# A change to a kernel

A Trainium2 kernel in raw Bass. Each change is traced through the code before it is run; then its result is given, and at the end why.

## The inputs

From the reference program:

~~~python
D_MODEL = 1024
BATCH = 1
SEQ = 1024
DEPTH = 2
N_MIXERS = 3
EPS = 1e-6
D_FF = 4 * D_MODEL
MLSTM_HEADS = 4
MLSTM_DV = D_MODEL // MLSTM_HEADS
MLSTM_DQK = MLSTM_DV // 2
MLSTM_CHUNK = 128
GATE_SOFTCAP = 15.0
MLSTM_QK = MLSTM_HEADS * MLSTM_DQK
MLSTM_IN = 2 * MLSTM_QK + 2 * D_MODEL + 2 * MLSTM_HEADS
DIFF_HEADS = 8
DIFF_DH = D_MODEL // (2 * DIFF_HEADS)
DIFF_DV = 2 * DIFF_DH
Q_BLOCK = 128
ROPE_THETA = 10000.0
SSD_INNER = 2 * D_MODEL
SSD_HEADDIM = 64
SSD_HEADS = SSD_INNER // SSD_HEADDIM
SSD_GROUPS = 8
SSD_STATE = 128
SSD_CONV = 4
SSD_CHUNK = 128
SSD_BC = SSD_GROUPS * SSD_STATE
SSD_CONV_DIM = SSD_INNER + 2 * SSD_BC
SSD_IN = SSD_INNER + SSD_CONV_DIM + SSD_HEADS
kernel_name = 'hybrid_mlstm_diffattn_ssd_trunk'
~~~

The reference program's inputs, by name, type and shape:

~~~text
x: float32 [1, 1024, 1024]
ln_mix: float32 [2, 1024]
ln_mlp: float32 [2, 1024]
w_up: float32 [2, 1024, 4096]
w_down: float32 [2, 4096, 1024]
ln_f: float32 [1024]
mlstm_w_in: float32 [1, 1024, 3080]
mlstm_b_gate: float32 [1, 8]
mlstm_norm: float32 [1, 1024]
mlstm_w_out: float32 [1, 1024, 1024]
diff_w_in: float32 [1, 1024, 3072]
diff_lam: float32 [1, 4, 64]
diff_norm: float32 [1, 128]
diff_w_out: float32 [1, 1024, 1024]
ssd_w_in: float32 [0, 1024, 6176]
ssd_conv_w: float32 [0, 4, 4096]
ssd_conv_b: float32 [0, 4096]
ssd_dt_bias: float32 [0, 32]
ssd_A_log: float32 [0, 32]
ssd_D: float32 [0, 32]
ssd_norm: float32 [0, 2048]
ssd_w_out: float32 [0, 2048, 1024]
~~~

## The kernel

This version passes the check below. Parts that the changes do not touch are left out, as marked.

~~~python
import math
import concourse.bass as bass
from concourse import mybir
from contextlib import ExitStack
import numpy as np
D = 1024
S = 1024
P = 128
NT = D // P
HALF = S // 2
NB = S // P
DFF = 4 * D
MH = 4
MV = D // MH
MQ = MV // 2
AH = 8
# ... lines 17 to 19 left out
PIECE = 2
# ... lines 21 to 32 left out
MAP = [slice(0, 64), slice(64, 128)]
LAM_INIT = 0.8 - 0.6 * math.exp(-0.3 * 1)
def rope_constants():
    dh = D // (2 * AH)
    inv = (np.float32(10000.0) ** (-np.arange(0, dh, 2, dtype=np.float32) / np.float32(dh))).astype(np.float32)
    ang = np.arange(S, dtype=np.float32)[None, :] * inv[:, None]
# ... lines 39 to 43 left out
        self.engine, self.sem, self.base, self.n = engine, sem, 0, 0
# ... lines 45 to 59 left out
def trunk(nc, x, ln_mix, ln_mlp, w_up, w_down, ln_f, m_w_in, m_b, m_norm, m_w_out,
# ... lines 61 to 67 left out
    LATE = [MV // P, 1]
    EARLY = [NT - n for n in LATE]
    EARLY_AT = [[(1, 0), (1, 1), (2, 0), (2, 1), (3, 0), (3, 1), (4, 0), (4, 1), (5, 1), (6, 1)],
                [(1, 0), (1, 1), (2, 0), (2, 1), (3, 0), (3, 1), (4, 0), (4, 1), (5, 0), (5, 1), (6, 0), (7, 0)]]
# ... lines 72 to 78 stand in the diff
    def tokens(role):
        return 2 - role
    UNITS = 8
    STAGES = 7
    UP_A = ["a11", "a12u", "s", "s", "a21", "s", "a22u"]
    DOWN_A = ["a11", "s", "s", "a21", "s", "a22d", "a12d"]
# ... lines 85 to 119 left out
    def norm_at(e, half=1):
# ... lines 121 to 130 left out
    hspill = nc.dram_tensor("hspill", [P, NT, S], f32, kind="Internal").ap()
    xs = nc.dram_tensor("xs", [STAGES, P, 2, 4, HALF], f32, kind="Internal").ap()
    with ExitStack() as ctx:
        def sem(name):
            return ctx.enter_context(nc.semaphore(name))
        def sb(name, shape, dt=f32, stack=ctx):
            return stack.enter_context(nc.sbuf_tensor(name, shape, dt))
        with ExitStack() as s:
            sb("ahead", [P, LENT[0], S], stack=s)
            third = [sb("third_hi", [P, NT, P], f32r, stack=s), sb("third_lo", [P, NT, P], f32r, stack=s)]
        h = sb("h", [P, NT, S])
        rstd_bc = sb("rstd_bc", [P, 2, HALF])
        acc = sb("acc", [P, 2, HALF])
        with ExitStack() as s:
            a12d = sb("a12d", [P, 4, HALF], stack=s)
        relu = sb("relu", [P, 2, HALF])
        sq = sb("sq", [P, 2, HALF])
        ident = sb("ident", [P, P])
# ... lines 149 to 151 left out
        gains = sb("gains", [P, 6 * NT + 1])
# ... lines 153 to 181 left out
        with ExitStack() as s:
            m_next = sb("m_next", [P, 4, S], stack=s)
            m_cur = sb("m_cur", [P, 4, S], stack=s)
            mo = sb("mo", [P, 2, S], stack=s)
# ... lines 186 to 190 left out
            rows_hl = sb("rows_hl", [P, S], f32r, stack=s)
            sel = sb("sel", [P, 2, P], f32r, stack=s)
            selc = sb("selc", [P, 64], stack=s)
        with ExitStack() as s:
            q_hi = sb("q_hi", [P, 2, S], f32r, stack=s)
            q_lo = sb("q_lo", [P, 2, S], f32r, stack=s)
            swap = sb("swap", [P, 2, S], stack=s)
            cosb = sb("cosb", [P, S], stack=s)
            sinb = sb("sinb", [P, S], stack=s)
            a_next = sb("a_next", [P, 3, S], stack=s)
            k_st = sb("k_st", [P, 2, S], f32r, stack=s)
            ee = sb("ee", [P, 2, S], stack=s)
# ... lines 203 to 205 left out
        def y_parts(layer):
            def part(which):
                def at(d, half):
                    return b_ring[2][:, which, 2 * d + half] if d < IN_RING[layer] else piece(one[which], d, half)
                return at
            return part(0), part(1)
        a11 = sb("a11", [P, 4, HALF])
# ... lines 213 to 216 left out
        RAW = {"a11": a11, "a12u": a12u, "a12d": a12d, "a21": a21, "a22u": a22u, "a22d": a22d, "s": s_blk}
# ... lines 218 to 223 left out
            return t.rearrange("p (k n) c -> p k (n c)", n=2)
        def h_block(i, role, q):
            half = tokens(role)
# ... lines 227 to 233 stand in the diff
        mv_cur, mk_cur, mq_cur = m_cur[:, 0:2], m_cur[:, 2], m_cur[:, 3]
        kw, em, pm, qs = (cb[:, 2 * j:2 * j + 2] for j in range(4))
        hnf = flat(hn[:, :, :])
# ... lines 237 to 239 left out
        g_li, g_nb = hnf[0:MH, 0:S], hnf[0:MH, S:2 * S]
        g_m = m_cur[0:MH, 0]
        g_out = m_cur[:, 1]
        gain = gains[:, 0:5 * NT].rearrange("p (e t) -> p e t", t=NT)
        ROW = [0, 2, 1, 3, 4]
        mgain = gains[:, 5 * NT:6 * NT]
        gain_rows = relu[0:6 * NT + 1, 1, 0:P]
        vtok = relu[:, :, :].rearrange("p a b -> p (a b)").rearrange("p (n d) -> p n d", d=P)
        o8 = sq[:, :, :].rearrange("p a b -> p (a b)").rearrange("p (n d) -> p n d", d=P)
        dps = ctx.enter_context(nc.psum_tensor("dps", [P, 2, HALF], f32))
        aps = ctx.enter_context(nc.psum_tensor("aps", [P, 4, HALF], f32))
        mps = ctx.enter_context(nc.psum_tensor("mps", [P, 2, HALF], f32))
        def x_bank(q):
            return aps[:, 2 * q:2 * q + 2]
        def z_bank(q):
# ... lines 255 to 261 stand in the diff
        x_ld = [sem(f"x_ld{d}") for d in range(NT)]
        w_ld = [sem("w_ld0"), sem("w_ld1")]
        w_split = sem("w_split")
        first_hi, second_hi = sem("first_hi"), sem("second_hi")
        const_ok = sem("const_ok")
        half_done = sem("half_done")
# ... lines 268 to 271 left out
        raw_ld = {n: sem(f"{n}_ld") for n in ("a11", "a12u", "a12d", "a21", "a22u", "a22d")}
# ... lines 273 to 284 left out
        xt_done, xt_copied = sem("xt_done"), sem("xt_copied")
        x_copied = sem("x_copied")
        sq_ready, sq_added, sq_summed = sem("sq_ready"), sem("sq_added"), sem("sq_summed")
# ... lines 288 to 292 left out
        dve_chain, act_chain, pool_chain = sem("dve_chain"), sem("act_chain"), sem("pool_chain")
# ... lines 294 to 318 left out
        def _(sp):
            def load_panel(g, slot, src):
                if g is not None:
                    sp.wait_ge(w_split, g - 2)
                sp.dma_start(w_raw[:, slot], src).then_inc(w_ld[slot], 16)
# ... lines 324 to 332 left out
            for j in range(2):
                sp.dma_start(gbias[32 * j:32 * j + MH, 0:1],
                             m_b[0, MH * j:MH * (j + 1)].rearrange("(p t) -> p t", t=1)).then_inc(const_ld, 16)
            sp.dma_start(lam[:, :, :], a_lam[0].partition_broadcast(P)).then_inc(const_ld, 16)
# ... lines 337 to 347 left out
            def load_tables():
                sp.wait_ge(hs_done, half_stage(0, UNITS - 1, 4, 1))
                sp.dma_start(cosb[:, :], cos_t).then_inc(cs_ld, 16)
                sp.dma_start(sinb[:, :], sin_t).then_inc(cs_ld, 16)
# ... lines 352 to 442 left out
            def load_a(name, src):
                sp.dma_start(RAW[name][:, :, :], src).then_inc(raw_ld[name], 16)
# ... lines 445 to 456 left out
            def mlp_loads(layer):
                if layer == 0:
                    sp.wait_ge(y_out, 4 * MH)
                else:
                    sp.wait_ge(oy_out, 2 * AH)
# ... lines 462 to 522 left out
        def _(pool):
            nc.gpsimd.memset(w_raw[:, 0], 0.0).then_inc(const_ok, 1)
            nc.gpsimd.memset(ident[:, :], 0.0).then_inc(pool_chain, 1)
# ... lines 526 to 546 left out
            def split(g, slot, use, first=False, piece=NT, free=None, to=None):
# ... lines 548 to 551 left out
                cuts = [slice(t, t + piece) for t in range(0, NT, piece)]
# ... lines 553 to 567 left out
            def split_early(layer, start, end):
                hi, lo = y_parts(layer)
                if start > 0:
                    pool.wait_ge(half_done, 2 * G_OUT[layer])
                    if layer == 1:
                        pool.wait_ge(on_ready, AH - 1)
                elif layer == 0:
                    pool.wait_ge(p_ready, 8 * (MH - 1))
                else:
                    pool.wait_ge(rot_ready, 2 * AH)
                for t in range(start, end):
# ... lines 579 to 582 left out
                    for half in range(2):
                        cuts = [slice(c, c + PIECE * P) for c in range(0, HALF, PIECE * P)]
                        if layer == 1 and t >= BY_ACT:
                            pool.wait_ge(y_act_hi, 2 * (t - BY_ACT) + half + 1)
# ... lines 587 to 600 left out
            def rotate(hd, j):
                x, partner = a_next[:, j], swap[:, j]
                pool.wait_ge(swapped[j], 64 * hd + 64)
                cuts = [slice(c, c + PIECE * P) for c in range(0, S, PIECE * P)]
# ... lines 605 to 612 left out
            def rotate_first(j):
                x, partner = a_next[:, j], swap[:, j]
                for half in range(2):
                    pool.wait_ge([first_swapped, swapped][half][j], 64)
                    done = first_rot if half == 0 else pool_rot
                    cuts = [slice(c, c + PIECE * P) for c in range(half * HALF, (half + 1) * HALF, PIECE * P)]
# ... lines 619 to 637 left out
            def a_sums(layer, unit):
# ... lines 639 to 643 left out
                for q in range(2):
                    pool.wait_ge(a_ready, half_stage(layer, unit - 1, 4 if up else 5, q))
                    nc.gpsimd.tensor_tensor(half_of(s_blk, q), half_of(a21, q), half_of(RAW[a22], q),
                                            ALU.add).then_inc(a_added, 1)
                pool.wait_ge(raw_ld["a11"], loaded_at(layer, unit))
# ... lines 649 to 668 left out
            for layer in range(2):
# ... lines 670 to 685 left out
                if layer == 0:
                    elsewhere[0] += 4
                    pool.wait_ge(cs_ld, 32)
# ... lines 689 to 696 left out
        def _(pe):
# ... lines 698 to 732 left out
            def sum_squares(e, to=mps):
                pe.wait_ge(act_ready, 16 * (e + 1))
                sum_half(0, to)
                sum_half(1, to).then_inc(ss_done, 1)
# ... lines 737 to 768 left out
            UP_OUT = ["x", "z", "z", "x", "x", "z", "x"]
            DOWN_OUT = ["x", "z", "x", "x", "z", "x", "z"]
# ... lines 771 to 806 left out
            def half_product(layer, unit, s, q, hook=None, first=None):
# ... lines 808 to 810 left out
                to = (x_bank if (UP_OUT if up else DOWN_OUT)[s] == "x" else z_bank)(q)
# ... lines 812 to 844 left out
            def mlp(layer):
# ... lines 846 to 862 left out
                for unit in range(UNITS):
                    for s in range(STAGES):
# ... lines 865 to 867 left out
                        if unit == s == 0:
                            broadcast_rstd(e, mps)
# ... lines 870 to 885 left out
            def second_tiles(layer, half, start, end):
                g, (hi, lo) = G_OUT[layer] + 1, y_parts(layer)
                slot, to = g % 2, aps[:, SECOND[layer][half]]
                if half == start == 0:
                    pe.wait_ge(w_split, g)
                for k in range(start, end):
                    rh, rl = piece(hi, k, half), piece(lo, k, half)
                    nc.tensor.matmul(to, w_hi[:, slot, k], rh, start=(k == 0), stop=False)
                    nc.tensor.matmul(to, w_lo[:, slot, k], rh, start=False, stop=False)
                    last = nc.tensor.matmul(to, w_hi[:, slot, k], rl, start=False, stop=(k == NT - 1))
# ... lines 896 to 910 left out
            def sum_pair(p):
                pe.wait_ge(sq_added, p + 1)
                for j in range(NB):
                    first = p == 0 and j == 0
                    last = nc.tensor.matmul(mps[:, 0, j:j + 1], squares_of(2 * p)[:, j // 4, (j % 4) * P:(j % 4 + 1) * P],
                                            ones[:, 0:1], start=first, stop=True, skip_group_check=not first)
                last.then_inc(ss_done if p == NT // 2 - 1 else sq_summed, 1)
            pe.wait_ge(const_ok, 4)
            for s in range(NT + 2):
                if s < NT:
                    d, b = s, 2 * (s % 2)
                    if d >= 2:
                        pe.wait_ge(xt_copied, d - 1)
                        pe.wait_ge(x_copied, d - 1)
                    pe.wait_ge(x_ld[d], 16)
# ... lines 926 to 934 stand in the diff
                if s >= 2:
                    d, to, both = s - 2, slice(0, 32 + MH), slice(0, 96 + MH)
                    if d == 0:
                        pe.wait_ge(gate_split, 1)
                    for half in range(2):
                        pe.wait_ge(act_ready, 2 * d + half + 1)
                        rh, rl = (piece(v, d, half) for v in one)
                        if d > 0:
                            nc.tensor.matmul(dps[to, half], w_hi[:, 0, d, to], rl, start=False, stop=False)
                        last = nc.tensor.matmul(dps[both, half], w_hi[:, 0, d, both], rh, start=(d == 0),
                                                stop=(d == NT - 1))
                        if d == 0:
# ... lines 947 to 954 stand in the diff
                pe.wait_ge(gate_act, 2)
                for c in range(NB):
                    last = nc.tensor.transpose(aps[:, c // 4, (c % 4) * P:(c % 4 + 1) * P],
                                               g_out[:, c * P:(c + 1) * P], ident[:, :])
# ... lines 959 to 966 left out
            def mlstm_chunks(hd, inputs, feed, early=lambda s, half: None):
                keys, vals, queries = inputs
                pe.wait_ge(nm_ready, hd + 1)
                for s in range(NB + 1):
                    if s < NB:
                        c, n, b = s, 8 * hd + s, s % 2
                        tok = slice(c * P, (c + 1) * P)
# ... lines 974 to 976 left out
                        nc.tensor.transpose(aps[:, b, 0:P], keys[:, tok], ident[:, :])
                        for j in range(2):
                            nc.tensor.transpose(aps[:, b, (1 + j) * P:(2 + j) * P], vals[:, j, tok], ident[:, :])
# ... lines 980 to 982 left out
                    if s >= 1:
# ... lines 984 to 994 left out
                        if c < NB - 1:
                            last = nc.tensor.matmul(mps[:, 0, 0:MV + 1], kw[:, b], vt[:, b], start=True, stop=True)
# ... lines 997 to 999 left out
            def mlstm_core(hd, feed):
# ... lines 1001 to 1003 left out
                for j in range(2):
                    pe.wait_ge(hy_ready, 2 * hd + j + 1)
                    for c in range(NB):
                        last = nc.tensor.transpose(aps[:, 2 * j + c // 4, (c % 4) * P:(c % 4 + 1) * P],
                                                   hn[:, c, j * P:(j + 1) * P], ident[:, :])
# ... lines 1009 to 1020 left out
            def last_y(half, j, to):
# ... lines 1022 to 1048 left out
            def scores(hd, m, first=False):
# ... lines 1050 to 1053 left out
                for c in range(2):
# ... lines 1055 to 1057 left out
                    for o in range(0, w, HALF):
                        e = max(min(w, o + HALF), o + 2 * P)
                        to = aps[:, 2 * c + o // HALF, 0:e - o]
# ... lines 1061 to 1144 left out
            with pe.Fori(0, AH // 2 - 1) as i:
                for a in range(2):
                    one_head(i, a)
            one_head(AH // 2 - 1, 0, FEED_LAST, FEED_LAST_AT, last=True)
            def last_rows(half):
                pe.wait_ge(on_ready, AH + half)
                for n in range(4):
                    last = nc.tensor.transpose(aps[:, 1 + 2 * half, n * P:(n + 1) * P], o8[:, 4 * half + n], ident[:, :])
                last.then_inc(oy_done, 1)
            def last_fill(s, j):
                last = 2 * (8 * (AH - 1) + NB - 1)
# ... lines 1156 to 1162 left out
            attention_rest(AH - 1, lambda n: None, last_fill)
# ... lines 1164 to 1166 left out
            pe.wait_ge(exp_done, 2 * 8 * AH)
# ... lines 1168 to 1185 left out
            last_sums(acc[:, 1], first=True)
            pe.wait_ge(last_square, 2)
            last_sums(a11[:, 1]).then_inc(ss_done, 1)
# ... lines 1189 to 1191 left out
            for n in range(4, NB):
                out_block(n)
        @block.scalar
        def _(act):
# ... lines 1196 to 1202 stand in the diff
                act.dma_start(w_raw[:, 0, :, 32 * j:32 * j + MH],
                              m_w_in[0][:, gcol0 + MH * j:gcol0 + MH * (j + 1)]
                              .rearrange("(t p) n -> p t n", p=P)).then_inc(gate_ld, 16)
            act.wait_ge(const_ok, 2)
            nc.scalar.activation(small[:, 0, 1:2], ident[:, 0:1], ACT.Square)
            act.wait_ge(gain_ready, 1)
            def emit(e, d, half, n, ready, value):
                cut = slice(half * HALF, (half + 1) * HALF)
                act.wait_ge(ready, value)
                act.wait_ge(act_ready, n - 1)
                src = h[:, d, cut]
                last = nc.scalar.activation(sq[:, half], src, ACT.Square)
                if half == tokens(1):
                    last = nc.scalar.activation(b_ring[d // 4][:, 0, d % 4], src, ACT.Copy,
# ... lines 1217 to 1219 left out
            def second_high_part(layer):
# ... lines 1221 to 1223 left out
                nc.scalar.activation(w_hi[:, 0], w_raw[:, 0], ACT.Copy).then_inc(second_hi, 1)
            def split_y(layer, between=None):
                for half in range(2):
                    if half == 1 and between is not None:
                        between()
                    if layer == 0:
                        act.wait_ge(y_out, 4 * (MH - 1) + 2 * (half + 1))
                    else:
                        act.wait_ge(oy_out, 2 * (AH - 1) + half + 1)
                    for t in range(EARLY[layer], NT):
                        cut = slice(half * HALF, (half + 1) * HALF)
                        nc.scalar.activation(piece(one[0], t, half), h[:, t, cut], ACT.Copy).then_inc(ysplit, 1)
# ... lines 1236 to 1244 left out
            def a_split(layer, unit, j):
# ... lines 1246 to 1257 left out
                elif name == "a11":
                    act.wait_ge(raw_ld["a11"], loaded_at(layer, unit))
# ... lines 1260 to 1265 left out
                nc.scalar.activation(kt_view(A_HI[a % 3]), half_of(RAW[name], q), ACT.Copy).then_inc(a_hi, 1)
            def b_split(layer, unit, s, q):
# ... lines 1268 to 1272 left out
                to = tiles_of(b_ring[g % 3][:, 0], q)
# ... lines 1274 to 1288 left out
                else:
# ... lines 1290 to 1298 left out
                    src = [h11, h11, h11, h12, h22, h11, h21][s]
# ... lines 1300 to 1307 left out
            def copy_out(layer, unit, s, q):
                act.wait_ge(hs_done, half_stage(layer, unit, s, q))
                if s == 0:
                    nc.scalar.activation(tiles_of(h11, q), x_bank(q), ACT.Copy).then_inc(p1_read, 1)
                elif s == 2:
                    nc.scalar.activation(tiles_of(h22, q), z_bank(q), ACT.Copy).then_inc(p5_read, 1)
                elif s == 3:
                    nc.scalar.activation(tiles_of(h12, q), x_bank(q), ACT.Copy).then_inc(u2_read, 1)
# ... lines 1316 to 1322 left out
            def last_emit(layer, n):
# ... lines 1324 to 1334 left out
                if e == 4:
                    to = h[:, d, cut]
                else:
                    to = piece(one[0], d, half)
# ... lines 1339 to 1413 left out
            def first_high_part(n):
# ... lines 1415 to 1420 left out
                nc.scalar.activation(w_hi[:, g % 2], w_raw[:, g % 2], ACT.Copy).then_inc(first_hi, 1)
# ... lines 1422 to 1431 left out
            def out_half(n, j):
# ... lines 1433 to 1436 left out
                nc.scalar.activation(fout[:, n, j * HALF:(j + 1) * HALF], out_bank(n, j), ACT.Copy,
                                     scale=rstd[:, n:n + 1]).then_inc(f_out[j], 1)
            def last_square_of(n):
                act.wait_ge(last_add, n + 1)
                act.wait_ge(act_ready, 16 * 4 + 13 + n)
                nc.scalar.activation(a11[:, n], h[:, 2 + n, HALF:S], ACT.Square).then_inc(last_square, 1)
            def last_scale_of(n):
                nc.scalar.activation(h[:, 2 + n, HALF:S], h[:, 2 + n, HALF:S], ACT.Copy,
                                     scale=gain[:, ROW[4], 2 + n:3 + n]).then_inc(emit_hi, 1)
            def mlp(layer):
# ... lines 1447 to 1464 stand in the diff
            act.wait_ge(z_ready, 3)
            ch.link(nc.scalar.activation(g_ti, g_z[0:MH], ACT.Tanh, scale=1.0 / CAP, bias=gbias[0:MH, 1:2]))
            ch.link(nc.scalar.activation(g_tf, g_z[32:32 + MH], ACT.Tanh, scale=1.0 / CAP,
                                         bias=gbias[32:32 + MH, 1:2]))
            ch.link(nc.scalar.activation(g_ex, g_tf, ACT.Exp, scale=-CAP))
            nc.scalar.activation(g_nlf, g_ex, ACT.Ln, bias=1.0)
            nc.scalar.activation(g_li, g_ti, ACT.Copy, scale=CAP).then_inc(gate_act, 1)
# ... lines 1472 to 1477 left out
            nc.scalar.activation(rows_hl[32:32 + MH], rows[32:32 + MH], ACT.Copy)
            nc.scalar.activation(rows_hl[0:MH], g_m, ACT.Copy, scale=-1.0).then_inc(gate_act, 1)
            act.wait_ge(gates_ready, 1)
            def mlstm_core(hd):
# ... lines 1482 to 1485 left out
                for s in range(NB + 1):
                    if s < NB:
# ... lines 1488 to 1491 left out
                        if c < NB - 1:
                            nc.scalar.activation(kw[:, b], aps[:, b, 0:P], ACT.Copy, scale=cols[:, 2, c, ds(hd, 1)])
                        nc.scalar.activation(vt[:, b, 0:MV], aps[:, b, P:3 * P], ACT.Copy).then_inc(v_ready, 1)
# ... lines 1495 to 1498 left out
                    if s >= 1:
                        c, n, b = s - 1, 8 * hd + s - 1, (s - 1) % 2
                        act.wait_ge(n_done, n + 1)
                        nc.scalar.activation(hn[:, c], aps[:, 2 + b, 0:MV + 1], ACT.Copy)
                        nc.scalar.activation(flat(relu[:, :, :])[:, b * MV:(b + 1) * MV], aps[:, 2 + b, 0:MV], ACT.Square,
                                             scale=(0.5 / MV) ** 0.5, accum_out=small[:, 3, c:c + 1]).then_inc(num_out, 1)
            def mlstm_last():
# ... lines 1506 to 1515 left out
                for s in range(NB + 1):
                    if s < NB:
# ... lines 1518 to 1521 left out
                        if c < NB - 1:
                            nc.scalar.activation(kw[:, b], aps[:, b, 0:P], ACT.Copy, scale=cols[:, 2, c, hd:hd + 1])
                        nc.scalar.activation(vt[:, b, 0:MV], aps[:, b, P:3 * P], ACT.Copy).then_inc(v_ready, 1)
# ... lines 1525 to 1536 left out
            def last_sigmoid():
                act.wait_ge(evac, 2 * G_OUT[0])
                nc.scalar.activation(mo[:, 1, HALF:S], mo[:, 1, HALF:S], ACT.Sigmoid).then_inc(sig_ready, 1)
# ... lines 1540 to 1549 left out
            def split_q(hd, c):
                if c == 0:
                    act.wait_ge(rot_ready, 2 * hd + 1)
                nc.scalar.activation(q_hi[MAP[c], c], a_next[MAP[c], 0], ACT.Copy).then_inc(qk_hi, 1)
            def split_k(hd):
                act.wait_ge(rot_ready, 2 * hd + 2)
                for c in range(2):
                    nc.scalar.activation(k_st[MAP[c], c], a_next[MAP[c], 1], ACT.Copy).then_inc(qk_hi, 1)
# ... lines 1558 to 1566 left out
            def attention_start(hd):
                exponentials(hd, 0)
                act.wait_ge(vt_done, hd + 1)
                for j in range(2):
                    last = nc.scalar.activation(vtok[:, 4 * j:4 * j + 4],
                                                mps[:, j].rearrange("p (n d) -> p n d", d=P), ACT.Copy)
                last.then_inc(vt_ready, 1)
            def step(hd, s, more=False, follows=True):
                m, n = s - 1, 8 * hd + s - 1
                for t in range(BATCHES[m]):
# ... lines 1577 to 1581 left out
                    nc.scalar.activation(at[:, 3 * t:3 * t + k],
                                         mps[:, u % 2, 0:k * P].rearrange("p (n d) -> p n d", d=P),
                                         ACT.Copy).then_inc(t_out, 1)
# ... lines 1585 to 1593 left out
                nc.scalar.activation(o8[:, m], mps[:, 0, 3 * P:4 * P], ACT.Copy,
                                     scale=small[:, 11, m:m + 1])
                nc.scalar.activation(acc[:, m % 2, 0:P], mps[:, 0, 3 * P:4 * P], ACT.Square,
# ... lines 1597 to 1600 left out
            def early_highs(t):
                act.wait_ge(oy_out, 2 * (t + 1))
                if t < IN_RING[1]:
                    act.wait_ge(rot_ready, 2 * AH)
                else:
                    act.wait_ge(half_done, 2 * G_OUT[1])
                hi, _ = y_parts(1)
                for half in range(2):
                    nc.scalar.activation(piece(hi, t, half), h[:, t, half * HALF:(half + 1) * HALF],
                                         ACT.Copy).then_inc(y_act_hi, 1)
            def attention_core(hd, more, between=lambda: None, behind=lambda s: None):
                for s in range(2, NB + 1):
                    step(hd, s, more)
                    behind(s)
                if more:
                    between()
                    attention_start(hd + 1)
                    step(hd + 1, 1)
            for c in range(2):
                split_q(0, c)
            split_k(0)
            attention_start(0)
# ... lines 1623 to 1629 stand in the diff
            emissions(3, G_OUT[1])
            mlp(1)
            out_half(1, 1)
            last_square_of(0)
# ... lines 1634 to 1642 left out
        def _(dve):
            ch = Chain(dve, dve_chain)
            def emit(e, d, half, n):
                cut = slice(half * HALF, (half + 1) * HALF)
# ... lines 1647 to 1652 left out
                nc.vector.tensor_tensor(acc[:, half], acc[:, half], sq[:, half], ALU.add).then_inc(act_ready, 1)
# ... lines 1654 to 1658 left out
            def rsqrt_seed(v, y):
                ch.link(nc.vector.tensor_scalar(y.bitcast(i32), v.bitcast(i32), -0.5,
                                                float(0x5F3759DF - 0x400000 - 0x80000000), ALU.mult, ALU.add))
            def rsqrt_step(v, y, t):
                ch.link(nc.vector.tensor_tensor(t, v, y, ALU.mult))
                ch.link(nc.vector.tensor_tensor(t, t, y, ALU.mult))
                return nc.vector.scalar_tensor_tensor(y, t, -1.5, y, ALU.add, ALU.mult)
# ... lines 1666 to 1672 left out
            def norm(e, sums=mps):
                dve.wait_ge(ss_done, norm_at(e))
                v, t = scratch(sums[:, 0], 2 * NB)
                ch.link(nc.vector.tensor_scalar(v, sums[:, 0, 0:NB], 0.5 / D, 0.5 * EPS, ALU.mult, ALU.add))
# ... lines 1677 to 1681 left out
            def norm_half(e, half, sums):
                cut = slice(4 * half, 4 * half + 4)
                dve.wait_ge(ss_done, norm_at(e, half))
                v, t = scratch(sums[:, 0], 2 * NB, 4)
                ch.link(nc.vector.tensor_scalar(v, sums[:, 0, cut], 0.5 / D, 0.5 * EPS, ALU.mult, ALU.add))
# ... lines 1687 to 1694 left out
            def add_h(g, d, half, done=None, bank=None):
                cut = slice(half * HALF, (half + 1) * HALF)
                dve.wait_ge(half_done, 2 * g + half + 1 if done is None else done)
                nc.vector.tensor_tensor(h[:, d, cut], h[:, d, cut], dps[:, half] if bank is None else bank,
                                        ALU.add).then_inc(evac, 1)
# ... lines 1700 to 1742 left out
            def b_rest(layer, unit, s, q):
# ... lines 1744 to 1754 left out
                else:
                    src = (a22d if s == 4 else h21) if unit == 0 else [h11, h11, h11, h12, h22, h11, h21][s]
# ... lines 1757 to 1792 left out
            def early_sum(layer, unit, which, q):
# ... lines 1794 to 1802 left out
                elif which == "s3":
                    dve.wait_ge(raw_ld["a11"], loaded_at(layer, unit))
# ... lines 1805 to 1818 left out
            def up_add(layer, unit, s, q):
                dve.wait_ge(hs_done, half_stage(layer, unit, s, q))
                n = read_at(layer, unit, q)
                if s == 1:
                    dve.wait_ge(p1_read, n)
                    t = tiles_of(h11, q)
                    nc.vector.tensor_tensor(t, t, z_bank(q), ALU.add).then_inc(p2_read, 1)
                elif s == 4:
                    dve.wait_ge(p5_read, n)
                    t = tiles_of(h22, q)
                    nc.vector.tensor_tensor(t, t, x_bank(q), ALU.add).then_inc(u3_read, 1)
                elif s == 5:
                    dve.wait_ge(u2_read, n)
                    t = tiles_of(h12, q)
                    nc.vector.tensor_tensor(t, t, z_bank(q), ALU.add).then_inc(p3_read, 1)
# ... lines 1834 to 1851 left out
            def down_add(layer, unit, s, q):
# ... lines 1853 to 1855 left out
                src = (x_bank if s in (0, 2, 3, 5) else z_bank)(q)
                to = h_block(i, role, q)
                nc.vector.tensor_tensor(to, to, src, ALU.add).then_inc(read, 1)
# ... lines 1859 to 1861 left out
            def mlp_rstd(layer):
                dve.wait_ge(bc_done, norm_at(2 * layer + 1))
                ch.link(nc.vector.tensor_copy(rstd_bc[:, :, :], mps[:, 0:2]))
                nc.vector.memset(acc[:, :, :], 0.0).then_inc(bc_read, 1)
# ... lines 1866 to 1975 left out
            def last_emit(layer, n):
# ... lines 1977 to 1979 left out
                cut = slice(half * HALF, (half + 1) * HALF)
# ... lines 1981 to 1983 left out
                add = nc.vector.tensor_tensor(acc[:, half], acc[:, half], a11[:, n % 2], ALU.add)
                if e == 4:
                    add.then_inc(act_ready, 1)
# ... lines 1987 to 1996 left out
                for c in range(4):
                    up(layer, c)
                    down(layer, c)
# ... lines 2000 to 2013 stand in the diff
                    ch.link(nc.vector.tensor_copy(w_hi[:, 0, :, 0:64], w_raw[:, 0, :, 0:64]))
                    nc.vector.tensor_tensor(w_hi[:, 0, :, 64:96 + MH], w_raw[:, 0, :, used],
                                            w_hi[:, 0, :, used].bitcast(f32), ALU.subtract).then_inc(gate_split, 1)
                    dve.wait_ge(gain_ready, 1)
# ... lines 2018 to 2025 stand in the diff
                ch.link(nc.vector.tensor_copy(z, dps[0:32 + MH, half]))
                nc.vector.tensor_tensor(z, z, dps[64:96 + MH, half], ALU.add).then_inc(evac, 1)
            dve.wait_ge(evac, 2)
# ... lines 2029 to 2039 left out
            dve.wait_ge(const_ld, 16 * 3)
# ... lines 2041 to 2046 left out
            nc.vector.tensor_reduce(lamc[:, 2:4], pairs.rearrange("p (a b) -> p a b", a=2),
                                    AX.X, ALU.add).then_inc(lam_sums, 1)
            nc.vector.tensor_scalar(again[:, 0:1], gains[:, 6 * NT:6 * NT + 1], 1.0 - LAM_INIT, None, ALU.mult)
            nc.vector.memset(g_out, 0.0)
            nc.vector.memset(rows_hl[:, :].bitcast(f32), 0.0)
            nc.vector.tensor_tensor(selc[:, :], ident[:, 0:64], ident[:, 64:128], ALU.add)
# ... lines 2053 to 2056 left out
            chunk = [slice(c * P, (c + 1) * P) for c in range(NB)]
            for c in range(NB):
                last = nc.vector.tensor_tensor_scan(out=g_nb[:, chunk[c]], data0=g_nlf[:, chunk[c]],
                                                    data1=g_nlf[:, chunk[c]], initial=0.0,
                                                    op0=ALU.add, op1=ALU.max)
            ch.link(last)
            g_g = g_out[0:MH]
            ch.link(nc.vector.tensor_tensor(g_g, g_li, g_nb, ALU.add))
            mlstm_takes(0, 16, 24)
            for c in range(NB):
# ... lines 2067 to 2071 left out
                end = slice((c + 1) * P - 1, (c + 1) * P)
# ... lines 2073 to 2110 left out
            def mlstm_core(hd, feed):
# ... lines 2112 to 2116 left out
                for s in range(NB + 1):
# ... lines 2118 to 2128 left out
                    if s >= 1:
                        c, n, b = s - 1, 8 * hd + s - 1, (s - 1) % 2
                        dve.wait_ge(n_done, n + 1)
                        if c == 0:
                            nc.vector.tensor_copy(st[:, 1], mps[:, 0, 0:MV + 1]).then_inc(st_ready, 1)
                        elif c < NB - 1:
                            dve.wait_ge(st_ready, (NB - 1) * hd + c)
                            nc.vector.scalar_tensor_tensor(st[:, 1 - b], st[:, b],
                                                           sc[:, c // 4, (c % 4 + 1) * P - 1:(c % 4 + 1) * P],
                                                           mps[:, 0, 0:MV + 1], ALU.mult,
                                                           ALU.add).then_inc(st_ready, 1)
# ... lines 2140 to 2200 left out
            def mlstm_last():
# ... lines 2202 to 2206 left out
                for s in range(NB):
# ... lines 2208 to 2216 left out
                    if s >= 1:
                        c, n, b = s - 1, 8 * hd + s - 1, (s - 1) % 2
                        dve.wait_ge(n_done, n + 1)
                        if c == 0:
                            nc.vector.tensor_copy(st[:, 1], mps[:, 0, 0:MV + 1]).then_inc(st_ready, 1)
                        else:
                            dve.wait_ge(st_ready, (NB - 1) * hd + c)
                            nc.vector.scalar_tensor_tensor(st[:, 1 - b], st[:, b],
                                                           sc[:, c // 4, (c % 4 + 1) * P - 1:(c % 4 + 1) * P],
                                                           mps[:, 0, 0:MV + 1], ALU.mult,
                                                           ALU.add).then_inc(st_ready, 1)
# ... lines 2228 to 2246 left out
                dve.wait_ge(first_reloaded, 16 * IN_RING[0])
# ... lines 2248 to 2278 left out
            def mask_and_max(hd, m):
                n, w = 8 * hd + m, P * (m + 1)
                for c in range(2):
                    dve.wait_ge(s_done, 2 * n + c + 1)
                    diag = aps[:, 2 * c + m // 4, (m % 4) * P:(m % 4 + 1) * P]
                    ch.link(nc.vector.tensor_tensor(diag, diag, mask_qk[:, :], ALU.add))
                    nc.vector.tensor_reduce(small[:, 7 + c, m:m + 1], flat(aps[:, 2 * c:2 * c + 2])[:, 0:w],
                                            AX.X, ALU.max, negate=True).then_inc(max_ready, 1)
            def combine(hd, m):
# ... lines 2288 to 2293 left out
                nc.vector.scalar_tensor_tensor(ee[:, 0, 0:w], ee[:, 1, 0:w], small[:, 1, m:m + 1],
                                               ee[:, 0, 0:w], ALU.mult, ALU.add).then_inc(comb_ready, 1)
            def head_root(hd):
                dve.wait_ge(o_out, 8 * hd + 8)
                v, t = scratch(aps[:, 1], 0)
                ch.link(nc.vector.tensor_scalar(v, small[:, 3], 0.5 / (D // AH), 0.5 * EPS, ALU.mult, ALU.add))
                ch.link(rsqrt_of_twice(v, small[:, 2], t))
# ... lines 2301 to 2314 left out
            def attention_rest(hd, feed, plan=FEED_AT, between=lambda: None):
                for s in range(2, NB):
                    mask_and_max(hd, s)
                    if s == 2:
                        between()
# ... lines 2320 to 2325 left out
            norm_half(2, 1, mps)
# ... lines 2327 to 2339 left out
            def one_head(hd, total=FEED, plan=FEED_AT, last=False):
                feed = head_feed(hd, total)
                feed.at = STARTED
                attention_rest(hd, feed, plan)
                split_q(hd + 1)
# ... lines 2345 to 2352 stand in the diff
                    head_root(hd)
                head_scale()
                combine(hd + 1, 0)
                feed(FEED)
# ... lines 2357 to 2361 left out
            with dve.Fori(0, AH - 2) as hd:
# ... lines 2363 to 2365 left out
            ch.straight(start + PER_HEAD * (AH - 2))
            one_head(AH - 2, FEED_LAST, FEED_LAST_AT, last=True)
            def last_root(half):
                cut = slice(4 * half, 4 * half + 4)
                v, t = scratch(aps[:, 1 + 2 * half], 0, 4)
                return v, small[:, 2, cut], t
            def last_root_start(half):
                v, y, t = last_root(half)
                dve.wait_ge(o_out, 8 * (AH - 1) + 4 * half + 4)
                ch.link(nc.vector.tensor_scalar(v, small[:, 3, 4 * half:4 * half + 4], 0.5 / (D // AH), 0.5 * EPS,
                                                ALU.mult, ALU.add))
# ... lines 2377 to 2381 left out
            def last_out(half):
                dve.wait_ge(oy_done, AH + half)
                nc.vector.tensor_scalar(h[:, AH - 1, half * HALF:(half + 1) * HALF], aps[:, 1 + 2 * half],
                                        again[:, 0:1], None, ALU.mult).then_inc(oy_out, 1)
            attention_rest(AH - 1, lambda n: None, between=lambda: head_out(AH - 2))
# ... lines 2387 to 2394 left out
            dve.wait_ge(oy_out, 2 * (AH - 1) + 1)
# ... lines 2396 to 2399 left out
            dve.wait_ge(first_reloaded, 16 * sum(IN_RING))
            add_h(G_OUT[1], 0, 0)
            last_out(1)
            ch.link(nc.vector.memset(acc[:, :, :], 0.0))
            dve.wait_ge(oy_out, 2 * AH)
# ... lines 2405 to 2407 left out
            def last_piece_add(n):
# ... lines 2409 to 2412 left out
                nc.vector.tensor_tensor(h[:, 2 + n, HALF:S], h[:, 2 + n, HALF:S], z_bank(1)[:, n],
                                        ALU.add).then_inc(last_add, 1)
# ... lines 2415 to 2424 left out
            nc.vector.tensor_tensor(acc[:, 1], acc[:, 1], a11[:, 0], ALU.add).then_inc(act_ready, 1)
# ... lines 2426 to 2445 left out
~~~

## The check

Each version is built for the chip and then run in the instruction-level simulator with its race detector on. The run must end, and the outputs must be finite and agree with the reference within bounds. A version can fail by a data race, a semaphore race, a deadlock, NaN or inf, wrong values, a read of memory that it has not written, or a refusal by the build. The simulator fills memory that was never written with NaN and refuses most reads of bytes that still belong to an earlier tile.

## Change 1, to the kernel above

~~~diff
--- before.py
+++ after.py
@@ -72,7 +72,7 @@
     SECOND = [[2, 3], [0, 2]]
     LENT = [4, 5]
     IN_RING = [2, 2]
-    BY_ACT = 1
+    BY_ACT = 0
     HID_OUT = [0, 2 * LATE[0]]
     def early_at(layer, t, half):
         return 2 * EARLY[0] * layer + 2 * t + half + 1
@@ -227,7 +227,9 @@
             t = 4 * (i - 1) + 2 * q
             return h[:, t:t + 2, half * HALF:(half + 1) * HALF]
         def squares_of(d):
-            return sq if d % 2 == 1 else (relu if d % 4 == 0 else acc)
+            if d % 2 == 1:
+                return [sq, relu][d // 2 % 2]
+            return [a11[:, 0:2], acc, a11[:, 2:4], a11[:, 0:2]][d // 2]
         def flat(t):
             return t.rearrange("p a b -> p (a b)")
         sc, gate_in, rows = sq, relu, flat(acc[:, :, :])
@@ -255,7 +257,7 @@
             return (dps if q == 0 else mps)[:, 0:2]
         def out_bank(n, j):
             return [aps[:, 2 * j], dps[:, j], mps[:, j]][n % 2 if n < 4 else (n - 2) % 3]
-        gain_ld, const_ld, cs_ld = sem("gain_ld"), sem("const_ld"), sem("cs_ld")
+        mix_ld, gain_ld, const_ld, cs_ld = sem("mix_ld"), sem("gain_ld"), sem("const_ld"), sem("cs_ld")
         gain_done, gain_ready = sem("gain_done"), sem("gain_ready")
         gate_split, z_ready = sem("gate_split"), sem("z_ready")
         gate_ld = sem("gate_ld")
@@ -926,9 +928,15 @@
                     for n in range(NB):
                         last = nc.tensor.transpose(aps[:, b + n // 4, (n % 4) * P:(n % 4 + 1) * P],
                                                    x_tok[:, n, d * P:(d + 1) * P], ident[:, :])
-                    last.then_inc(xt_done, 1)
-                if s == 0:
-                    pe.wait_ge(gain_ld, 16 * 5)
+                        if n % 4 == 3:
+                            last.then_inc(xt_done, 1)
+                        if s == 0 and n == 3:
+                            pe.wait_ge(mix_ld, 16)
+                            nc.tensor.transpose(mps[:, 1, 0:2 * NT], gain_rows[0:2 * NT],
+                                                ident[0:2 * NT, 0:2 * NT]).then_inc(gain_done, 1)
+                if s == 2:
+                    pe.wait_ge(gain_ld, 16 * 4)
+                    pe.wait_ge(gain_ready, 1)
                     n_rows = 6 * NT + 1
                     nc.tensor.transpose(mps[:, 1, 0:n_rows], gain_rows,
                                         ident[0:n_rows, 0:n_rows]).then_inc(gain_done, 1)
@@ -947,8 +955,9 @@
                             nc.tensor.matmul(dps[to, half], w_hi[:, 0, d, to], rl, start=False, stop=False)
                         if d == NT - 1:
                             last.then_inc(half_done, 1)
-                    if s % 2 == 1:
-                        sum_pair((s - 3) // 2)
+                    if s % 2 == 0 and s >= 4:
+                        sum_pair((s - 4) // 2)
+            sum_pair(NT // 2 - 1)
             half_panel(G_MIX[0], G_MIX[0] % 2, 0, *one, hooks={3: lambda: broadcast_rstd(0)})
             half_panel(G_MIX[0], G_MIX[0] % 2, 1, *one)
             def gate_transposes():
@@ -1196,7 +1205,7 @@
             for row, src in ((0, ln_mix), (2 * NT, ln_mlp), (4 * NT, ln_f), (5 * NT, m_norm), (6 * NT, a_norm)):
                 src = src.rearrange("(t p) -> t p", p=P) if len(src.shape) == 1 else src.rearrange(
                     "e (t p) -> (e t) p", p=P)
-                act.dma_start(gain_rows[row:row + src.shape[0]], src).then_inc(gain_ld, 16)
+                act.dma_start(gain_rows[row:row + src.shape[0]], src).then_inc(mix_ld if row == 0 else gain_ld, 16)
             gcol0 = 2 * MH * MQ + 2 * D
             act.wait_ge(const_ok, 1)
             for j in range(2):
@@ -1447,18 +1456,25 @@
                 for c in range(4):
                     up(layer, c)
                     down(layer, c)
+            cuts = [slice(0, HALF), slice(HALF, S)]
+            def second_copy(d):
+                act.wait_ge(xt_done, 2 * d + 2)
+                nc.scalar.activation(h[:, d, cuts[1]], aps[:, 2 * (d % 2) + 1], ACT.Copy).then_inc(x_copied, 1)
             for d in range(NT):
-                cuts = [slice(0, HALF), slice(HALF, S)]
-                act.wait_ge(xt_done, d + 1)
-                nc.scalar.activation(h[:, d, cuts[1]], aps[:, 2 * (d % 2) + 1], ACT.Copy).then_inc(x_copied, 1)
+                if d > 0:
+                    second_copy(d)
                 for half in range(2):
                     act.wait_ge([xt_copied, x_copied][half], d + 1)
                     nc.scalar.activation(piece(one[0], d, half), h[:, d, cuts[half]], ACT.Copy,
                                          scale=gain[:, ROW[0], d:d + 1]).then_inc(emit_hi, 1)
-                if d % 2 == 1 and d >= 3:
-                    act.wait_ge(sq_added, d // 2)
-                elif d % 2 == 0 and d >= 4:
-                    act.wait_ge(sq_summed, d // 2 - 1)
+                    if d == half == 0:
+                        second_copy(d)
+                if d == 3:
+                    act.wait_ge(gain_ready, 2)
+                elif d % 2 == 1 and d >= 5:
+                    act.wait_ge(sq_added, d // 2 - 1)
+                elif d == 6:
+                    act.wait_ge(sq_summed, 1)
                 for half in range(2):
                     last = nc.scalar.activation(squares_of(d)[:, half], h[:, d, cuts[half]], ACT.Square)
                 last.then_inc(sq_ready, 1)
@@ -1623,7 +1639,7 @@
             step(0, 1, follows=False)
             with act.Fori(0, AH - 2) as hd:
                 attention_core(hd, True)
-            attention_core(AH - 2, True, between=lambda: early_highs(1))
+            attention_core(AH - 2, True, between=lambda: [early_highs(t) for t in range(IN_RING[1])])
             early_highs(2)
             attention_core(AH - 1, False, behind=lambda s: early_highs(s + 1) if s + 1 < EARLY[1] else second_high_part(1) if s == 6 else None)
             split_y(1)
@@ -2000,14 +2016,17 @@
             def add_squares(p):
                 dve.wait_ge(sq_ready, 2 * p + 2)
                 to = squares_of(2 * p)
-                nc.vector.tensor_tensor(to[:, :, :], to[:, :, :], sq[:, :, :], ALU.add).then_inc(sq_added, 1)
+                nc.vector.tensor_tensor(to[:, :, :], to[:, :, :], squares_of(2 * p + 1)[:, :, :],
+                                        ALU.add).then_inc(sq_added, 1)
+            def first_copy(d):
+                dve.wait_ge(xt_done, 2 * d + 1)
+                nc.vector.tensor_copy(h[:, d, 0:HALF], aps[:, 2 * (d % 2)]).then_inc(xt_copied, 1)
             for s in range(NT + 1):
-                if s < NT:
-                    dve.wait_ge(xt_done, s + 1)
-                    nc.vector.tensor_copy(h[:, s, 0:HALF], aps[:, 2 * (s % 2)]).then_inc(xt_copied, 1)
+                if s < NT and (s % 2 == 0 or s == 1):
+                    first_copy(s)
                 if s == 0:
                     dve.wait_ge(gain_done, 1)
-                    nc.vector.tensor_copy(gains[:, :], mps[:, 1, 0:6 * NT + 1]).then_inc(gain_ready, 1)
+                    nc.vector.tensor_copy(gains[:, 0:2 * NT], mps[:, 1, 0:2 * NT]).then_inc(gain_ready, 1)
                 if s == 1:
                     used = slice(0, 32 + MH)
                     dve.wait_ge(gate_ld, 32)
@@ -2018,8 +2037,14 @@
                 if s >= 1:
                     for half in range(2):
                         emit(0, s - 1, half, 2 * (s - 1) + half)
-                if s >= 2 and s % 2 == 0:
-                    add_squares(s // 2 - 1)
+                if s in (2, 4, 6):
+                    first_copy(s + 1)
+                if s == 2:
+                    dve.wait_ge(gain_done, 2)
+                    nc.vector.tensor_copy(gains[:, 2 * NT:6 * NT + 1],
+                                          mps[:, 1, 2 * NT:6 * NT + 1]).then_inc(gain_ready, 1)
+                if s in (3, 5, 7, 8):
+                    add_squares((s - 2) // 2)
             for half in range(2):
                 z = g_z[0:32 + MH, half * HALF:(half + 1) * HALF]
                 dve.wait_ge(half_done, half + 1)
@@ -2345,8 +2370,8 @@
                 feed(sum(plan[NB][1:]))
                 split_k(hd + 1)
                 if last:
+                    head_root(hd)
                     feed(FEED)
-                    head_root(hd)
                     mask_and_max(hd + 1, 0)
                 else:
                     mask_and_max(hd + 1, 0)
~~~

### Trace

1. Hunks, in order.
- `BY_ACT` goes from 1 to 0, a Pool condition against `y_act_hi`.
- `squares_of` maps odd d to sq/relu and even d to `a11[:, 0:2]`, acc, `a11[:, 2:4]`, `a11[:, 0:2]`.
- New semaphore `mix_ld`.
- PE: `xt_done` rises twice per d; a 16-row gain transpose is added at s=0, n=3; the full one moves to s=2; `sum_pair` shifts.
- ACT DMAs: row 0 counts on `mix_ld`, the other four on `gain_ld`.
- ACT: `second_copy`, and new waits before the squares.
- ACT: `early_highs(0)` and `(1)` both run in the `between` of head 6.
- DVE: `add_squares` operands, `first_copy` order, a split gains copy.
- DVE: `head_root(hd)` precedes `feed(FEED)` in the last branch.

2. Which bytes hold which squares? d=0..7 gives a11[0:2], sq, acc, relu, a11[2:4], sq, a11[0:2], relu. Pairs: p0 = a11[0:2]+sq, p1 = acc+relu, p2 = a11[2:4]+sq, p3 = a11[0:2]+relu. All are [P,2,HALF] f32 in SBUF, so `to[:, :, :]` and the slices in `sum_pair` keep their shapes.

3. Does relu at d=3 overwrite `gain_rows` (relu[0:49, 1, 0:128]) too soon? ACT runs `act.wait_ge(gain_ready, 2)` first. The second increment is DVE's s=2 copy, behind `gain_done` 2, which is PE's last read of the rows. PE had waited `mix_ld` 16 and `gain_ld` 64, so all five DMAs have landed. The overwrite is ordered.

4. Reuse of the others. d=5 rewrites sq: wait is `sq_added` ≥ 5//2-1 = 1, i.e. add_squares(0) has read it. d=7 rewrites relu: `sq_added` ≥ 2, i.e. add_squares(1). d=6 rewrites a11[0:2], which DVE sums and PE reads: `sq_summed` ≥ 1 comes from `sum_pair(0)`, itself behind `sq_added` 1. d=2 and d=4 are first uses. Each rewrite has its readers behind it.

5. `xt_done`. PE increments at n=3 (2d+1) and n=7 (2d+2). DVE's `first_copy` waits 2d+1 and reads bank 2(d%2); ACT's `second_copy` waits 2d+2 and reads the next bank. PE writes bank b+1 while DVE reads bank b: different banks, so no collision. PE returns to a pair at d≥2 after `xt_copied` and `x_copied` ≥ d-1, the counts for d-2. DVE copies 0, 1, then 2, 3 at s=2, 4, 5 at s=4 and 6, 7 at s=6, in order, so `xt_copied` = d+1 still names copy d.

6. ACT at d=0: the half-0 emission waits `xt_copied` 1, then `second_copy(0)`, then half 1 waits `x_copied` 1. For d>0 the copy comes first. `emit_hi` keeps its order.

7. Gains. The first transpose is gain_rows[0:16] by a 16×16 identity into mps[:,1,0:16], on bytes that the `mix_ld` DMA wrote (two rows of ln_mix give 16 partitions). The other DMAs write partitions 16 to 48, disjoint. DVE copies 0:16 after `gain_done` 1. The second transpose rewrites 0:49 of that bank after PE waits `gain_ready` 1, so DVE's read is over. `sum_pair` works in mps bank 0, so its accumulation bits survive the transpose.

8. Does DVE's later read of gains[:, 48] for `again` see its own second copy? The Trainium skill's Vector engine page says draining alone does not make a same-engine read-after-write safe. No direct wait on `gain_ready` 2 is printed on DVE, but add_squares(1) waits `sq_ready` 4, ACT's d=3 increment, and ACT passed `gain_ready` 2 before it. The order holds transitively. Emissions before that use row 0 only, columns 0:8, behind DVE's own `gain_ready` 1.

9. Can the pipeline lock? First trips: PE s=0 posts `xt_done` 1 and blocks on `mix_ld`, an ACT DMA that waits on none of this. DVE copies 0, takes gain_done 1, posts gain_ready 1, and ACT proceeds. DVE s=1 posts gate_split and act_ready 1, 2, which PE s=2 needs. DVE s=2: first_copy(2) at xt_done 5, emit of d=1, then first_copy(3) at xt_done 7. PE s=3 needs xt_copied 2, x_copied 2 and the completed s=2; all are already available. `gain_done` 2 is PE s=2.

10. Middle: ACT d=3 blocks on gain_ready 2 only after its emission, and DVE s=2 supplies it without needing d=3's emission. DVE s=4 wants xt_done 11 from PE s=5; PE s=4 ends in sum_pair(0), needing sq_added 1 from DVE s=3. DVE s=6 wants xt_done 15; PE s=6 ends in sum_pair(1), needing sq_added 2 from DVE s=5, which needs sq_ready 4. That closes too.

11. Last: DVE s=7 does p2 (sq_ready 6), s=8 does p3 (sq_ready 8); ACT d=7 needs sq_added 2 from s=5. PE s=8 does sum_pair(2), and after the loop sum_pair(3) waits sq_added 4. `ss_done` comes from p=3 only.

12. a11 in a new period. It is allocated after the closed m_next and q_hi stacks, so it may share some of their bytes. m_next is filled from the later panels, and PE issues `half_panel` after sum_pair(3); matmuls complete in order on TensorE, so an evacuation waiting on that panel's half_done comes after PE's reads. The placement of `x_tok` and `g_z` is left out; if either lies in a11 it would race, but no printed line places them there. DVE's z write follows add_squares(3) on DVE itself, and `gate_in` is named as relu, which suggests g_z is there.

13. `BY_ACT = 0`. Pool now waits `y_act_hi` 2t+half+1 for t=0 as well. ACT posts two per t, in the order 0, 1, then 2, then `s + 1` = 3..6 below EARLY[1] = 7. Counts match. early_highs(0) waits `oy_out` 2 and `rot_ready` 16; early_highs(1), already in the same slot, waited 4 and 16. So no heavier wait enters ACT, and h tile 0 is complete by `oy_out`. Pool's remaining uses are left out.

14. `head_root(6)` before `feed(FEED)`. It waits `o_out` 56 and uses scratch in aps bank 1. Score m=0 of head 7 touches banks 0 and 2 only, and o_out follows ACT's head-6 exponentials, so the bank is idle. Could PE need the delayed evacuations before o_out 56? The other branch also runs head_root before its final feed(FEED), but with another plan; FEED_LAST_AT is left out. Nothing printed shows a cycle.

15. Weighing: every printed count and reuse agrees. The riskiest new access is the d=6 square over a11[:, 0:2], closed by `act.wait_ge(sq_summed, 1)`. Residual doubt lies in the unseen aliases of a11 and the last feed plan, a race or a hang. The forecast is that the version passes.

Verdict before the run: it passes the check (chance of passing: 77 in 100).

### Result

The version failed with a data race.

~~~text
RaceCondition: Single-core race (core 0)
WRITE(relu) without proper synchronization with prior op READ(relu) which is DVE instruction #32, but this WRITE is only synchronized with DVE instructions through #30.
Prior Instruction I-13884 : DVE TensorTensor wait:S[sq_ready]>=8 out=[dt.float32@a11_set:[[2048, 128], [1, 1024]]] in=[dt.float32@a11_set:[[2048, 128], [1, 1024]], dt.float32@relu_set:[[1024, 128], [1, 1024]]] op=AluOpType.add  update:S[sq_added]++1
Current Instruction I-13886 : DVE TensorCopy wait:S[half_done]>=1 out=[dt.float32@relu_set:[[1024, 36], [1, 512]]] in=[dt.float32@dps_set:[[1024, 36], [1, 512]]]  update:S[dve_chain]++1
~~~

## Trying a fix

The prior line is `add_squares(3)`: a DVE add behind `sq_ready` 8 that reads relu (d=7 now squares there) and posts `sq_added` 4. The current line is DVE's first `ch.link(nc.vector.tensor_copy(z, dps[0:32 + MH, half]))`, writing relu behind `half_done` 1. The read is DVE #32; the write is ordered only through #30, likely emission 15, whose `act_ready` 15 PE awaits before half 0's last product. PE's `sum_pair(2)` supplies `sq_added` 3, but `sum_pair(3)` follows both `half_done` increments. Before the change pair 3 was acc and sq, and relu's pair 2 was covered. The new `squares_of` set this off; queue order does not cover it. DVE needs all four `sq_added` completions; one wait before the loop covers both halves and keeps the new buffers.

~~~diff
--- before.py
+++ after.py
@@ -2046,4 +2046,5 @@
                 if s in (3, 5, 7, 8):
                     add_squares((s - 2) // 2)
+            dve.wait_ge(sq_added, NT // 2)
             for half in range(2):
                 z = g_z[0:32 + MH, half * HALF:(half + 1) * HALF]
~~~

`sq_added` reaches exactly 4 with `add_squares(3)`, so both z copies come after its read of relu. All four increments precede the wait on DVE and depend on nothing behind it, so it adds no deadlock. The remaining risk is a fault hidden behind this one: left-out users of a11's bytes against `sum_pair(3)`, the Pool lines behind `BY_ACT`, or the moved `head_root` with the last feed plan. Their printed counts agree, so passing is likely. Chance of passing: 80 in 100.

The patched version passed the check.

The pass confirms that the wait orders relu's last read before both `z` writes, and that no further fault shows under the check; nothing was run on a chip. It cures the reported race and gives up no line of the change. By the printed order, `sum_pair(NT // 2 - 1)` placed before PE's last products would also do; that was not run. The hunks for `BY_ACT` and `head_root` were not tested alone.

## Why change 1 failed

The detector's message shows the deciding rule here: with no explicit drain between them, this write after a read on one engine needs a semaphore path from the read's completion. Before the change, relu's last DVE read was `add_squares(2)`, and PE took its signal in `sum_pair(2)` before posting `half_done`.

On a chip the harm is unclear and not run: the Vector engine page measures stale same-engine reads after writes, but not a write overtaking an earlier read.

The trace in hindsight. Step 12 went wrong. It wrote "DVE's z write follows add_squares(3) on DVE itself" and inferred that `g_z` lies in relu, then closed on issue order. Step 8 had refused the drain as an order for a read after a write; the same demand for a semaphore was not made here.

Following `half_done` back would have shown the gap: `last.then_inc(half_done, 1)` stands before the added `sum_pair(NT // 2 - 1)`. Step 4 checked only reuse within the squares, not the next owner of relu. Step 15 then wrote that "every printed count and reuse agrees", which is false for this reuse of relu, and it named the d=6 square as the riskiest access. The patched version puts the missing wait directly in front of that owner.

To carry over. When a change gives a scratch buffer a new last reader, find the buffer's next writer, even on the same engine, and trace a semaphore wait at or before that writer back, directly or through other engines, to the completion of the reader or of a later compute instruction on the reader's in-order engine, or, if reader and writer share an engine, find an explicit drain between them.
